# A change to a kernel

A Trainium2 kernel in raw Bass. Each change is traced through the code before it is run; then its result is given, and at the end why.

## The inputs

From the reference program:

~~~python
D_MODEL = 1024
BATCH = 1
SEQ = 256
DEPTH = 2
GRID_W = 64
CTX_LEN = 256
N_MIXERS = 3
Q_BLOCK = 128
ROPE_THETA = 10000.0
NORM_EPS = 1e-6
N_MOD = 6
MLA_HEADS = 8
MLA_Q_LORA = 512
MLA_KV_LORA = 256
MLA_NOPE = 128
MLA_ROPE = 64
MLA_V = 128
CONV_WIDTH = 3
CONV_DIM = D_MODEL
GQA_HEADS = 16
GQA_KV_HEADS = 8
GQA_HEAD_DIM = 128
MOE_GROUPS = 4
MOE_EXPERTS_PER_GROUP = 8
MOE_EXPERTS = MOE_GROUPS * MOE_EXPERTS_PER_GROUP
MOE_TOP_K = 2
MOE_FF = 512
MOE_BLOCK = 128
HEAD_DIM = 64
ATTN_Q_HEADS = D_MODEL // (2 * HEAD_DIM)
ATTN_KV_HEADS = max(1, ATTN_Q_HEADS // 4)
RET_HEADS = D_MODEL // (2 * HEAD_DIM)
ATTN_WIDTH = ATTN_Q_HEADS * HEAD_DIM
KV_WIDTH = ATTN_KV_HEADS * HEAD_DIM
RET_WIDTH = RET_HEADS * HEAD_DIM
MIX_WIDTH = ATTN_WIDTH + RET_WIDTH
IN_WIDTH = ATTN_WIDTH + 2 * KV_WIDTH + 4 * RET_WIDTH
WINDOW = 128
ATTN_BLOCK = 128
RET_CHUNK = 128
RET_THETA = 10000.0
D_FF = ((8 * D_MODEL // 3 + 127) // 128) * 128
LN_EPS = 1e-5
GN_EPS = 1e-6
def setup_inputs(seed=0):
    out = dict(first_inputs(seed))
    for name, value in second_inputs(seed + 1).items():
        if name != "x":
            out[name + "_2"] = value
    return out
def setup_inputs(seed=0):
    import zlib
    import numpy as np
    out = dict(_drawn_inputs(seed))
    spreads = {}
    factors = {'mla_g_q': 8.0,
     'mla_g_kv': 6.688,
     'moe_b_group': 12.473,
     'attn_sinks_2': 37.618,
     'norm_ffn_g': 3.768,
     'moe_b_expert': 6.032}
    for name, (base, spread) in spreads.items():
        noise = np.random.default_rng([zlib.crc32(name.encode()), seed]).standard_normal(out[name].shape)
        drawn = base * np.exp(spread * noise) if base else spread * noise
        out[name] = __import__('jax').numpy.asarray(drawn.astype(out[name].dtype))
    for name, factor in factors.items():
        out[name] = (out[name] * factor).astype(out[name].dtype)
    return out
~~~

## The kernel

This version passes the check below. Parts that the changes do not touch are left out, as marked.

~~~python
from contextlib import ExitStack
import concourse.bass as bass
import numpy as np
from concourse import mybir
F32 = mybir.dt.float32
F32R = mybir.dt.float32r
I32 = mybir.dt.int32
ACT = mybir.ActivationFunctionType
ALU = mybir.AluOpType
X = mybir.AxisListType.X
P = 128
D = 1024
KD = D // P
TL = 256
TA = 512
# ... lines 16 to 18 left out
NOPE, ROPE, DV = 128, 64, 128
# ... lines 20 to 28 left out
LAYERS = 2
D_FF = 2816
FFT = D_FF // P
HD = 64
AH, AKV, RH = 8, 2, 8
ALPHA = (2 * LAYERS) ** 0.25
LN_EPS, GN_EPS = 1e-5, 1e-6
MASKED = -1e30
RING = 6
SLOT = 4096
RING_2 = 4
UNIT = 1024
UNITS = (RING - RING_2) * SLOT // (2 * UNIT)
MIXER_UNITS = 4 * 5 + KD
CONV_AHEAD = 3
FFN_UNITS = 2 * FFT + KD * 3
# ... lines 45 to 51 left out
    before = np.triu(np.ones((P, P), f), 1)
# ... lines 53 to 90 left out
    own = np.where(q >= k, 0.0, MASKED).astype(f)
    prev = np.where(q - k + P < P, 0.0, MASKED).astype(f)
    mask = np.concatenate([own, prev, own], axis=1)
    log_gamma = np.log1p(-np.exp2(-5.0 - np.arange(RH, dtype=f))).astype(f)
    diff = np.arange(TL, dtype=f)[None, :] - np.arange(P, dtype=f)[:, None]
    decay = [np.where(diff >= 0, np.exp(np.maximum(diff, 0.0) * g), 0.0).astype(f) for g in log_gamma]
    mix = np.concatenate([np.cos(a), np.sin(a), np.cos(r), np.sin(r), turn_a, turn_r, head_mean, mask,
                          ones / f(D)] + decay, axis=1).astype(f)
    return base, mla, mix
VEC = {}
VEC_WIDTH = 0
for _name, _width in (("cond", 2 * KD), ("b_mod", 2 * 48), ("norm_mix", 2 * KD), ("norm_ffn", 2 * KD),
                      ("final", KD), ("g_q", 4), ("g_kv", 2), ("conv", 3 * KD), ("ln", LAYERS * 6 * KD),
                      ("router", 2 * KD * 36), ("router_bias", 2 * 36), ("sinks", LAYERS * AH)):
    VEC[_name] = VEC_WIDTH
    VEC_WIDTH += _width
ACT_PER_LAYER = 0
DVE_PER_LAYER = 75
SPLITS_PER_LAYER = 2 * FFN_UNITS + MIXER_UNITS
assert SPLITS_PER_LAYER % UNITS == 0
class Signal:
    def __init__(self, sem, base=0, per_turn=0):
        self.sem, self.base, self.n, self.per_turn = sem, base, base, per_turn
class Lane:
    def __init__(self, eng, line, spare):
        self.eng, self.line, self.spare, self.turn, self.last = eng, line, spare, None, None
    def wait(self, signal, value):
        value += signal.base
        if self.turn is not None and signal.per_turn:
            value = self.turn * signal.per_turn + value
        self.eng.wait_ge(signal.sem, value)
    def inc(self, ins, signal=None):
        signal = signal or self.line
        ins.then_inc(signal.sem, 1)
        signal.n += 1
        self.last = (signal, signal.n - signal.base)
    def join(self):
        self.wait(*self.last)
    def settle(self):
        self.eng.sem_inc(self.spare.sem, 1)
def program(nc, xT, vec, base_c, mla_c, mix_c, w, out):
    ctx = ExitStack()
    with ctx:
# ... lines 134 to 143 left out
        def shared(name, count, turns=0):
            if name not in reused:
                reused[name] = [ctx.enter_context(nc.semaphore(name)), 0]
            sem, base = reused[name]
            reused[name][1] += count
            return Signal(sem, base, count * turns)
        ring_at = used_bytes[0]
        ring = sb("ring", [P, RING, SLOT])
        XT = sb("XT", [P, KD, TA])
# ... lines 153 to 162 left out
        ps = ctx.enter_context(nc.psum_tensor("ps", [P, 8, 512], F32))
# ... lines 164 to 187 left out
        loop_line = {"act": sig("loop_line_act", ACT_PER_LAYER), "dve": sig("loop_line_dve", DVE_PER_LAYER)}
        loads, frees, arrivals, place_of, before = [], [], [], [], []
# ... lines 190 to 192 left out
        def plan(src, shape, freed_by):
# ... lines 194 to 207 left out
            signal, value, turn = (*freed_by, 0)[:3]
            frees.append((signal.sem, signal.base + signal.per_turn * turn + value))
# ... lines 210 to 212 left out
        def slot_ready(L, n, later=0):
# ... lines 214 to 216 left out
        def begin(L, name):
            s = counters[name]
            if s:
                value = 3 * s
                if L.turn is not None:
                    value = L.turn * (3 * PER_LAYER_STAGES) + value
                L.eng.wait_ge(stages_done.sem, value)
                if L.turn is not None:
                    L.settle()
        def end(L, name):
            if L.last:
                L.join()
            L.eng.sem_inc(stages_done.sem, 1)
            counters[name] += 1
        def high(ap):
            return ap.bitcast(F32)
        FOLD = sb("FOLD", [P, 2])
        COND = place("COND", [P, KD, 32], F32, arena_at)
        class Mod:
            def __init__(self, l):
# ... lines 237 to 241 left out
                for signal in (self.rows, self.rows_kept, self.turned):
                    signal.per_turn = 6
# ... lines 244 to 247 left out
            def weights(self, s):
                return slot(self.first + s).rearrange("p (k n) -> p k n", k=KD)
            def pe(self, L):
                begin(L, "pe")
                L.wait(self.cond, 2)
                with L.eng.Fori(0, 2) as turn:
# ... lines 254 to 264 left out
                    for s in range(6):
# ... lines 266 to 271 left out
                        for i in range(2):
                            for j in range(4):
                                k = 2 * j + i
                                mm = L.eng.matmul(ps[32 * j:32 * (j + 1), 1 + s % 2, :], COND[:, k, :], self.weights(s)[:, k, :],
# ... lines 276 to 282 left out
            def act(self, L):
                begin(L, "act")
                L.wait(self.cond, 1)
                L.inc(L.eng.activation(COND[:, :, 0:2], vcol("cond", 2 * KD).rearrange("p (k a) -> p k a", a=2), ACT.Silu), self.cond)
                with L.eng.Fori(0, 2) as turn:
                    L.turn = turn
                    for s in range(6):
# ... lines 290 to 292 left out
                        L.inc(L.eng.copy(RS[:, s % 2, :], ps[:, 1 + s % 2, :]), self.rows_kept)
                L.turn, L.last = None, (self.rows_kept, 12)
                end(L, "act")
            def dve(self, L):
# ... lines 297 to 301 left out
                with L.eng.Fori(0, 2) as turn:
# ... lines 303 to 305 left out
                    L.eng.tensor_tensor(mod[:, half, :], ps[:, 0, 0:48].rearrange("p (c a) -> p c a", a=2),
                                        b[:, half].unsqueeze(2).to_broadcast([P, 24, 2]),
                                        ALU.add).then_inc(self.kept.sem, 1)
                L.turn = None
                L.last = (self.kept, 3)
                L.join()
                for which, name in enumerate(("norm_mix", "norm_ffn")):
                    g = vcol(name, KD, KD * self.l).unsqueeze(2).to_broadcast([P, KD, 2])
                    at = KD * (3 * which + 1)
                    L.inc(L.eng.scalar_tensor_tensor(out=gain[:, which], in0=mod[:, at:at + KD, :], scalar=1.0,
                                                     in1=g, op0=ALU.add, op1=ALU.mult))
# ... lines 317 to 320 left out
        def stream_high(L, made, k, signals):
            L.wait(made, k + 1)
            L.inc(L.eng.copy(XS[:, 0, k, :], XT[:, k, 0:TL]), signals[0])
        def stream_low(L, k, signals):
            L.wait(signals[0], k + 1)
            L.inc(L.eng.tensor_tensor(XS[:, 1, k, :], XT[:, k, 0:TL], high(XS[:, 0, k, :]), ALU.subtract), signals[1])
        class Norm:
# ... lines 328 to 345 left out
            def act(self, L):
# ... lines 347 to 350 left out
                for k in range(0, KD, 2):
                    L.inc(L.eng.activation(A[:, k, 0:T], XT[:, k, 0:T], ACT.Square), self.sq_act)
                if self is norms[2]:
                    for i in range(CONV_AHEAD):
                        conv.round_weights(L, i)
                if self is norms[4]:
                    for u in range(2):
                        ffns[0].round_weights(L, u)
                L.wait(self.var, 1)
                L.inc(L.eng.activation(RS[:, 0, 0:T], RS[:, 0, 0:T], ACT.Sqrt), self.std)
                if self is norms[4]:
                    for u in range(2, UNITS):
                        ffns[0].round_weights(L, u)
                if self.which < 2:
                    gain, mod = GAIN[self.l], MOD[self.l]
                    for k in range(KD):
# ... lines 367 to 371 left out
                        if self is norms[2] and k:
                            conv.round_stream(L, k - 1)
                    if self is norms[2]:
# ... lines 375 to 379 left out
            def dve(self, L):
# ... lines 381 to 384 left out
                for k in range(1, KD, 2):
                    L.inc(L.eng.tensor_tensor(A[:, k, 0:T], XT[:, k, 0:T], XT[:, k, 0:T], ALU.mult), self.sq_dve)
                if self is norms[2]:
                    for i in range(CONV_AHEAD):
                        conv.split_weights(L, i)
                L.wait(self.sums, 1)
                L.inc(L.eng.tensor_scalar(RS[:, 0, 0:T], ps[:, 6, 0:T], 1.0 / D, NORM_EPS, ALU.mult, ALU.add), self.var)
                if self is norms[4]:
                    for u in range(2):
                        ffns[0].split_weights(L, u)
                L.wait(self.std, 1)
                L.inc(L.eng.reciprocal(RS[:, 0, 0:T], RS[:, 0, 0:T]))
                L.join()
                for k in range(KD):
                    if self.which < 2:
                        L.inc(L.eng.tensor_tensor(A[:, k, 0:T], XT[:, k, 0:T], RS[:, 0, 0:T], ALU.mult), self.scaled)
                        if self is norms[2] and k >= 2:
                            conv.split_stream(L, k - 2)
                    else:
                        L.inc(L.eng.scalar_tensor_tensor(out=XT[:, k, 0:T], in0=XT[:, k, 0:T],
# ... lines 405 to 408 left out
                if self is norms[2]:
                    for k in (KD - 2, KD - 1):
                        conv.split_stream(L, k)
                if self.which == 2:
                    for k in (KD - 2, KD - 1):
                        stream_low(L, k, self.split)
                    for u in range(2, UNITS):
                        ffns[0].split_weights(L, u)
                end(L, "dve")
        class LayerNorm:
# ... lines 419 to 430 left out
            def mean_tile(self, L, added, k, value=None):
# ... lines 432 to 434 left out
                mm = L.eng.matmul(ps[:, self.banks[0], 0:TL], MEAN, XT[:, k, 0:TL], start=k == 0, stop=k == KD - 1)
# ... lines 436 to 443 left out
            def act(self, L):
# ... lines 445 to 449 left out
                for k in range(KD):
                    L.wait(self.scaled, k + 1)
                    L.inc(L.eng.activation(XT[:, k, 0:TL], XT[:, k, 0:TL], ACT.Identity,
# ... lines 453 to 457 left out
            def dve(self, L):
                L.wait(self.mean, 1)
                for k in range(KD):
                    L.inc(L.eng.tensor_tensor(LN_TILES[:, k, 0:TL], XT[:, k, 0:TL], ps[:, self.banks[0], 0:TL], ALU.subtract), self.centred)
                if self.next:
                    stage, later = self.next
                    stage.split_weights(L, UNITS - 1, later)
                L.wait(self.sums, 1)
                L.inc(L.eng.tensor_scalar(RS[:, 0, 0:TL], ps[:, self.banks[1], 0:TL], LN_EPS / ALPHA ** 2, None, ALU.add), self.var)
                L.wait(self.std, 1)
                L.inc(L.eng.reciprocal(RS[:, 0, 0:TL], RS[:, 0, 0:TL]))
                L.join()
                for k in range(KD):
                    L.inc(L.eng.scalar_tensor_tensor(out=XT[:, k, 0:TL], in0=LN_TILES[:, k, 0:TL],
# ... lines 472 to 494 left out
        class Mla:
# ... lines 496 to 677 left out
            def dve(self, L):
# ... lines 679 to 696 left out
                def rotate(out_ap, bank, signal, tokens):
                    out_ap, part = out_ap[0:ROPE, 0:tokens], T1[0:ROPE, 0:tokens]
# ... lines 699 to 706 left out
                for h in range(HEADS):
# ... lines 708 to 718 left out
                    for bank in range(2):
                        L.eng.wait_ge(self.turned.sem, 2 * h + bank + 1)
# ... lines 721 to 728 left out
        def gated_tile(L, l, which, tokens, ready, value, bank, m):
            L.wait(ready, value)
            for c in range(tokens // TL):
                xs = XT[:, m, c * TL:(c + 1) * TL]
# ... lines 733 to 735 left out
        class Moe:
# ... lines 737 to 820 left out
            def weights(self, a, which):
# ... lines 822 to 831 left out
            def pe(self, L):
# ... lines 833 to 877 left out
                with pe.Fori(0, EXPERTS // 2) as pair:
                    for a in range(2):
# ... lines 880 to 883 left out
                        with pe.Fori(lo, hi) as b:
# ... lines 885 to 891 left out
                            mm.then_inc(self.hidden.sem, 1)
# ... lines 893 to 922 left out
            def act(self, L):
                act, NT = L.eng, self.NT
                begin(L, "act")
                def store_rows(t):
# ... lines 927 to 929 left out
                    L.inc(act.copy(self.ROWS[t % 2], ps[:, 1 + 2 * (t % 2):3 + 2 * (t % 2), :].rearrange("p b n -> p (b n)")),
                          self.rows_kept)
                    L.join()
# ... lines 933 to 942 left out
                def keep_tokens():
                    act.copy(self.XB.rearrange("p c a -> p (c a)"), ps[:, 3, :]).then_inc(self.x_kept.sem, 1)
                act.wait_ge(self.block_turned.sem, 1)
                keep_tokens()
                with act.Fori(0, EXPERTS // 2) as pair:
                    for a in range(2):
                        lo, hi = self.range_of(act, pair, a)
                        with act.Fori(lo, hi) as b:
                            act.wait_ge(self.hidden.sem, b + 1)
                            act.activation(self.SG[CAP:P], ps[0:CAP, 0, :], ACT.Silu).then_inc(self.gated.sem, 1)
# ... lines 953 to 957 left out
                            act.copy(self.YS, ps[:, 7, :]).then_inc(self.y_kept.sem, 1)
# ... lines 959 to 966 left out
            def dve(self, L):
                v, NT, NB = L.eng, self.NT, self.NB
                begin(L, "dve")
                def lanes(ap, n):
                    return ap.to_broadcast([P, NT, n])
                def row(ap, n):
                    return ap.unsqueeze(1).to_broadcast([P, NT, n])
                def step(ins, signal=None):
                    L.inc(ins, signal)
                    L.join()
                def first_of_largest(values, n, cand, one_hot):
                    step(v.tensor_reduce(self.M1[:, :, 0], values, X, ALU.max))
                    step(v.tensor_tensor(cand, values, lanes(self.M1, n), ALU.is_ge))
                    step(v.scalar_tensor_tensor(out=cand, in0=cand, scalar=-64.0, in1=row(IOTA[:, 0:n], n),
                                                op0=ALU.mult, op1=ALU.add))
                    step(v.tensor_reduce(self.M1[:, :, 0], cand, X, ALU.min))
                    step(v.tensor_tensor(one_hot, cand, lanes(self.M1, n), ALU.is_equal))
                def softmax(values, out_ap, n, turn):
                    step(v.tensor_reduce(self.M1[:, :, 0], values, X, ALU.max))
                    step(v.tensor_tensor(out_ap, values, lanes(self.M1, n), ALU.subtract), self.less_max)
                    L.wait(self.exps, turn)
                    step(v.tensor_reduce(self.M1[:, :, 0], out_ap, X, ALU.add))
                    step(v.reciprocal(self.M2[:, :, 0], self.M1[:, :, 0]))
                    step(v.tensor_tensor(out_ap, out_ap, lanes(self.M2, n), ALU.mult))
                def pick(out_ap, values, weights, n):
                    t = self.TMP[:, :, 0:n]
                    step(v.tensor_tensor(t, values, weights, ALU.mult))
                    step(v.tensor_reduce(out_ap[:, :, 0], t, X, ALU.add))
# ... lines 995 to 1000 left out
                step(v.tensor_tensor(self.GB, self.GP, row(bias[:, 0:GROUPS], GROUPS), ALU.add))
# ... lines 1002 to 1005 left out
                group4 = self.OG.unsqueeze(3).to_broadcast([P, NT, GROUPS, PER_GROUP])
                for o, values in ((self.EL, self.LOG[:, :, GROUPS:36].rearrange("p t (g j) -> p t g j", g=GROUPS)),
                                  (self.EB, bias[:, GROUPS:36].rearrange("p (g j) -> p g j", g=GROUPS).unsqueeze(1)
                                   .to_broadcast([P, NT, GROUPS, PER_GROUP]))):
                    step(v.tensor_tensor(by_group, values, group4, ALU.mult))
                    step(v.tensor_reduce(o, by_expert, X, ALU.add))
                softmax(self.EL, self.ES, PER_GROUP, 2)
                step(v.tensor_tensor(self.EB, self.ES, self.EB, ALU.add))
                for c in range(2):
                    first_of_largest(self.EB, PER_GROUP, self.CE, self.OE[c])
                    pick(self.WT[c], self.ES, self.OE[c], PER_GROUP)
                    step(v.scalar_tensor_tensor(out=self.EB, in0=self.OE[c], scalar=MASKED, in1=self.EB, op0=ALU.mult, op1=ALU.add))
                    step(v.tensor_tensor(self.O32[c].rearrange("p t (g j) -> p t g j", g=GROUPS),
                                         self.OE[c].unsqueeze(2).to_broadcast([P, NT, GROUPS, PER_GROUP]), group4, ALU.mult))
                step(v.tensor_tensor(self.BOTH, self.O32[0], self.O32[1], ALU.add), self.chosen)
                step(v.tensor_tensor(self.WS, self.WT[0], self.WT[1], ALU.add))
# ... lines 1022 to 1027 left out
                step(v.tensor_scalar(self.NBLK[0:EXPERTS, :], self.CNT[0:EXPERTS, :], float(CAP), 1.0, ALU.is_gt, ALU.add))
                for r in range(2, -(-self.T // CAP)):
                    step(v.scalar_tensor_tensor(out=self.NBLK[0:EXPERTS, :], in0=self.CNT[0:EXPERTS, :], scalar=float(r * CAP),
                                                in1=self.NBLK[0:EXPERTS, :], op0=ALU.is_gt, op1=ALU.add))
# ... lines 1032 to 1035 left out
                for c in range(2):
                    step(v.tensor_tensor(self.TMP, ps[:, 5, 0:32 * NT].rearrange("p (t e) -> p t e", t=NT), self.O32[c], ALU.mult))
                    step(v.tensor_reduce(self.RANK[c][:, :, 0], self.TMP, X, ALU.add))
                    pick(self.BLK[c], row(self.FIRST[:, 0:EXPERTS], EXPERTS), self.O32[c], EXPERTS)
                    step(v.tensor_scalar(self.QUOT[c], self.RANK[c], float(CAP), None, ALU.is_ge))
                    for r in range(2, -(-self.T // CAP)):
                        step(v.scalar_tensor_tensor(out=self.QUOT[c], in0=self.RANK[c], scalar=float(r * CAP), in1=self.QUOT[c],
                                                    op0=ALU.is_ge, op1=ALU.add))
                    step(v.tensor_tensor(self.BLK[c], self.BLK[c], self.QUOT[c], ALU.add))
                    step(v.scalar_tensor_tensor(out=self.RANK[c], in0=self.QUOT[c], scalar=-float(CAP), in1=self.RANK[c],
                                                op0=ALU.mult, op1=ALU.add))
                for t in range(NT):
                    for c in range(2):
                        L.inc(v.tensor_scalar(self.AT_PLACE[t][c].rearrange("p (j a) -> p j a", j=2),
                                              IOTA[:, 0:CAP].unsqueeze(1).to_broadcast([P, 2, CAP]),
# ... lines 1051 to 1058 left out
                step(v.tensor_scalar(self.TAB, tab, 2.0, HALF_ROW, ALU.mult, ALU.add))
                step(v.tensor_tensor(self.TAB, self.TAB, self.EMPTY, ALU.add))
# ... lines 1061 to 1069 left out
                def make_sum(t):
# ... lines 1071 to 1075 left out
                    L.inc(v.scalar_tensor_tensor(out=o, in0=self.PAIRS[t % 2][:, 1, :], scalar=self.WT[1][:, t, :],
                                                 in1=o, op0=ALU.mult, op1=ALU.add), self.sum_made)
                make_sum(0)
                for t in range(NT):
# ... lines 1080 to 1082 left out
                    for k in range(KD):
                        xs = XT[:, k, t * P:(t + 1) * P]
                        ins = v.scalar_tensor_tensor(out=xs, in0=self.sum_by_features(t, k),
                                                     scalar=MOD[self.l][:, 5 * KD + k, t * P // TL:t * P // TL + 1], in1=xs,
                                                     op0=ALU.mult, op1=ALU.add)
# ... lines 1088 to 1133 left out
        CONV_WS = place("CONV_WS", [P, 2, UNITS, UNIT], F32R, conv_at)
        CONV_XS = place("CONV_XS", [P, 2, KD, TL], F32R, conv_at + 4 * 2 * UNITS * UNIT)
        assert conv_at + 4 * (2 * UNITS * UNIT + 2 * KD * TL) <= arena_at + 4 * ARENA_W
        CONV_BS = place("CONV_BS", [P, 2, KD, TL], F32R, A_at)
        class Conv:
# ... lines 1139 to 1154 left out
            def parts(self, i):
                return [CONV_WS[:, j, i % UNITS, :].rearrange("p (k n) -> p k n", k=KD) for j in range(2)]
            def round_stream(self, L, k):
                L.wait(norms[2].done, k + 1)
                L.inc(L.eng.copy(CONV_XS[:, 0, k, :], A[:, k, 0:TL]), self.x_high)
            def split_stream(self, L, k):
                L.eng.wait_ge(self.x_high.sem, k + 1)
                L.inc(L.eng.tensor_tensor(CONV_XS[:, 1, k, :], A[:, k, 0:TL], high(CONV_XS[:, 0, k, :]), ALU.subtract), self.x_split)
            def round_weights(self, L, i):
                if i % 4 == 0:
                    slot_ready(L, self.slots[i // 4])
                if i >= UNITS:
                    L.eng.wait_ge(self.tiles.sem, i - UNITS + 1)
                L.inc(L.eng.copy(self.parts(i)[0], self.unit(i)), self.w_high)
            def split_weights(self, L, i):
                L.wait(self.w_high, i + 1)
                high_part, low_part = self.parts(i)
                L.inc(L.eng.tensor_tensor(low_part, self.unit(i), high(high_part), ALU.subtract), self.w_split)
            def pe(self, L):
                pe = L.eng
                for i in range(4 * KD):
# ... lines 1176 to 1182 left out
                    moving = CONV_XS if i < self.y_first else CONV_BS
                    high_part, low_part = self.parts(i)
                    for k in range(KD):
# ... lines 1186 to 1190 left out
                        pe.matmul(o, high_part[:, k, :], moving[:, 0, k, :], start=k == 0, stop=False)
                        pe.matmul(o, high_part[:, k, :], moving[:, 1, k, :], start=False, stop=False)
                        mm = pe.matmul(o, low_part[:, k, :], moving[:, 0, k, :], start=False, stop=k == KD - 1)
                    L.inc(mm, self.tiles)
                end(L, "pe")
            def act(self, L):
                act = L.eng
                begin(L, "act")
                for i in range(CONV_AHEAD, UNITS):
                    self.round_weights(L, i)
                for i in range(4 * KD):
                    part, t = i // 4, i % 4
                    if i < self.y_first and part % 3 == 0:
# ... lines 1204 to 1206 left out
                        L.inc(act.copy(CG[:, t, :], ps[:, i % 8, 0:TL]), self.gate_in)
                    if i + UNITS < 4 * KD:
                        self.round_weights(L, i + UNITS)
                    if i < self.y_first and part % 3 == 2:
                        m = 4 * (part // 3) + t
                        L.eng.wait_ge(self.kept.sem, 8 * (part // 3) + 4 + t + 1)
                        L.inc(act.copy(CONV_BS[:, 0, m, :], BZ[:, m, :]), self.x_high)
                end(L, "act")
            def dve(self, L):
# ... lines 1216 to 1220 left out
                for i in range(CONV_AHEAD, UNITS):
                    self.split_weights(L, i)
                def split_gated(m):
                    L.eng.wait_ge(self.x_high.sem, KD + m + 1)
                    L.inc(v.tensor_tensor(CONV_BS[:, 1, m, :], BZ[:, m, :], high(CONV_BS[:, 0, m, :]), ALU.subtract), self.x_split)
                for i in range(4 * KD):
# ... lines 1227 to 1237 left out
                    if i + UNITS < 4 * KD:
                        self.split_weights(L, i + UNITS)
                    if kind == 1:
                        L.join()
                        L.inc(v.tensor_scalar(CZ[:, t, :], CU[:, t, 0:TL], taps[:, 0, m:m + 1], None, ALU.mult))
                        for j in (1, 2):
                            L.join()
                            L.inc(v.scalar_tensor_tensor(out=CZ[:, t, :], in0=CU[:, t, j:j + TL], scalar=taps[:, j, m:m + 1],
                                                         in1=CZ[:, t, :], op0=ALU.mult, op1=ALU.add))
                        L.join()
# ... lines 1248 to 1270 left out
        HS = place("HS", [P, 2, FFT, TL], F32R, heads_at)
        YS = place("YS", [P, KD, 2, TL], F32R, ys_at)
        XS = place("XS", [P, 2, KD, TL], F32R, A_at)
        WS = place("WS", [P, 2, UNITS, UNIT], F32R, ring_at + 4 * RING_2 * SLOT)
        after_hidden = 2 * FFT * TL
        SA, HF = ([arena[:, after_hidden + (2 * j + i) * TL:after_hidden + (2 * j + i + 1) * TL] for i in range(2)] for j in range(2))
        MIXC = take(4 * TL + 3 * P + 3 * P + P + RH * TL)
        Y, O4, O2 = (A[:, 2 * i:2 * i + 2, :].rearrange("p k t -> p (k t)").rearrange("p (m t) -> p m t", m=4) for i in range(3))
        COS_A, SIN_A, COS_R, SIN_R = (MIXC[:, i * TL:(i + 1) * TL] for i in range(4))
        TURN_A, TURN_R, HEAD_MEAN = (MIXC[:, 4 * TL + i * P:4 * TL + (i + 1) * P] for i in range(3))
        MASK = MIXC[:, 4 * TL + 3 * P:4 * TL + 6 * P]
        MEAN = MIXC[:, 4 * TL + 6 * P:4 * TL + 7 * P]
        DECAY = MIXC[:, 4 * TL + 7 * P:].rearrange("p (h t) -> p h t", h=RH)
        LNP = sb("LNP", [P, 6 * KD + 2 * AH])
        SINK, SINK_LESS = LNP[:, 6 * KD:6 * KD + AH], LNP[:, 6 * KD + AH:]
        class Ffn:
            def __init__(self, ln, use, gu, dn):
                self.ln, self.gu, self.dn = ln, gu, dn
                self.w_high = shared("split_high", FFN_UNITS)
                self.w_split = shared("split_ready", FFN_UNITS)
                self.w_used = shared("split_used", FFN_UNITS)
                for signal in (self.w_high, self.w_split, self.w_used):
                    signal.per_turn = SPLITS_PER_LAYER
                self.x_split = stream_split(2 * use, 1)[1]
                self.silu = shared("ffn_silu", FFT, 2)
                self.hidden = shared("ffn_hidden", FFT, 2)
                self.h_high = shared("ffn_h_high", FFT, 2)
                self.h_split = shared("ffn_h_split", FFT, 2)
                self.y_added = shared("ffn_y_added", KD, 2)
            def plan(self, l):
                gu = w[self.gu][l].rearrange("(k p) (a n) -> p k a n", p=P, a=2)
                first = len(loads)
                for s in range(FFT // 2):
                    plan(gu[:, :, :, 2 * P * s:2 * P * (s + 1)], (KD, 2, 2 * P), (self.w_split, 4 * s + 4, l))
                for m in range(KD):
                    plan(columns(w[self.dn][l], P * m, P * (m + 1)), (FFT, P), (self.w_split, 2 * FFT + 3 * m + 3, l))
                if l == 0:
                    self.first = first
            def unit(self, u):
                if u < 2 * FFT:
                    f, a = u // 2, u % 2
                    n = self.first + f // 2
                    wv = slot(n).rearrange("p (k a n) -> p k a n", k=KD, a=2)
                    return n, wv[:, :, a, f % 2 * P:(f % 2 + 1) * P], range(KD)
                m, third = (u - 2 * FFT) // 3, (u - 2 * FFT) % 3
                n = self.first + FFT // 2 + m
                tiles = range(KD * third, min(KD * (third + 1), FFT))
                wv = slot(n)[:, 0:FFT * P].rearrange("p (k n) -> p k n", k=FFT)
                return n, wv[:, tiles.start:tiles.stop, :], tiles
            def parts(self, u):
                count = len(self.unit(u)[2])
                return [WS[:, j, u % UNITS, 0:count * P].rearrange("p (k n) -> p k n", k=count) for j in range(2)]
            def units_used(self, L, count):
                L.wait(self.w_used, count + UNITS)
            def round_weights(self, L, u, later=0):
                n, source, _ = self.unit(u)
                slot_ready(L, n, later)
                self.units_used(L, u + 1 - UNITS + later * SPLITS_PER_LAYER)
                L.inc(L.eng.copy(self.parts(u)[0], source), self.w_high)
            def split_weights(self, L, u, later=0):
                wh, wl = self.parts(u)
                L.wait(self.w_high, u + 1 + later * SPLITS_PER_LAYER)
                L.inc(L.eng.tensor_tensor(wl, self.unit(u)[1], high(wh), ALU.subtract), self.w_split)
            def pe(self, L):
                def products(u, out_ap, moving):
                    L.wait(self.w_split, u + 1)
                    wh, wl = self.parts(u)
                    tiles = self.unit(u)[2]
                    total = KD if u < 2 * FFT else FFT
                    for i, k in enumerate(tiles):
                        if u < 2:
# ... lines 1342 to 1350 stand in the diff
                        L.wait(self.hidden, f - 1)
                    for a in range(2):
                        products(2 * f + a, ps[:, 2 * (f % 2) + a, 0:TL], XS)
                for m in range(KD):
                    if m >= 2:
                        L.wait(self.y_added, m - 1)
                    for third in range(3):
                        products(2 * FFT + 3 * m + third, ps[:, 4 + m % 2, 0:TL], HS)
                    if m >= 1:
                        self.ln.mean_tile(L, self.y_added, m - 1)
                self.ln.mean_tile(L, self.y_added, KD - 1)
                end(L, "pe")
            def act(self, L):
                act = L.eng
                def round_weights(u):
                    if u < FFN_UNITS:
                        self.round_weights(L, u)
                for f in range(FFT):
                    round_weights(UNITS + 2 * f)
                    self.units_used(L, 2 * f + 1)
                    if f >= 2:
                        L.wait(self.hidden, f - 1)
                    L.inc(act.activation(SA[f % 2], ps[:, 2 * (f % 2), 0:TL], ACT.Silu), self.silu)
                    round_weights(UNITS + 2 * f + 1)
                    L.wait(self.hidden, f + 1)
                    L.inc(act.copy(HS[:, 0, f, :], HF[f % 2]), self.h_high)
                for u in range(UNITS + 2 * FFT, FFN_UNITS):
                    round_weights(u)
                stage, later = self.next
                for u in range(UNITS):
                    stage.round_weights(L, u, later)
                end(L, "act")
            def dve(self, L):
                v = L.eng
                def split_weights(u):
                    if u < FFN_UNITS:
                        self.split_weights(L, u)
                for f in range(FFT):
                    split_weights(UNITS + 2 * f)
                    L.wait(self.silu, f + 1)
                    self.units_used(L, 2 * f + 2)
                    if f >= 2:
                        L.wait(self.h_split, f - 1)
                    L.inc(v.tensor_tensor(HF[f % 2], SA[f % 2], ps[:, 2 * (f % 2) + 1, 0:TL], ALU.mult), self.hidden)
                    split_weights(UNITS + 2 * f + 1)
                    L.wait(self.h_high, f + 1)
                    L.inc(v.tensor_tensor(HS[:, 1, f, :], HF[f % 2], high(HS[:, 0, f, :]), ALU.subtract), self.h_split)
                stage, later = self.next
                for m in range(KD):
                    for third in range(3):
                        split_weights(2 * FFT + UNITS + 3 * m + third)
                    if m >= KD - 2:
                        stage.split_weights(L, m - (KD - 2), later)
                    self.units_used(L, 2 * FFT + 3 * m + 3)
                    L.inc(v.scalar_tensor_tensor(out=XT[:, m, 0:TL], in0=ps[:, 4 + m % 2, 0:TL], scalar=0.5 / ALPHA,
                                                 in1=XT[:, m, 0:TL], op0=ALU.mult, op1=ALU.add), self.y_added)
                for u in range(2, UNITS - 1):
                    stage.split_weights(L, u, later)
                end(L, "dve")
        VALUE_UNIT, GATE_UNIT, Y_UNIT, B_UNIT = 12, 16, 20, 24
        class Mixer:
            ROTATED = ([("ka", 0)] + [("qa", t) for t in range(4)] + [("qr", t) for t in range(4)] + [("kr", t) for t in range(4)])
            VALUE_STEP, GATE_STEP, STEPS = 13, 17, 21
            PAIRS = 4
            def __init__(self, ln):
                self.ln = ln
                self.w_high = shared("split_high", MIXER_UNITS)
                self.w_split = shared("split_ready", MIXER_UNITS)
                self.w_used = shared("split_used", MIXER_UNITS)
                for signal in (self.w_high, self.w_split, self.w_used):
                    signal.per_turn = SPLITS_PER_LAYER
                self.x_high, self.x_split = stream_split(1, 1)
                self.key_tile = sig("mix_key_tile", 1)
# ... lines 1424 to 1450 left out
                self.y_added = sig("mix_y_added", 4)
# ... lines 1452 to 1464 left out
            def weights(self, j, width):
                return slot(self.first + j)[:, 0:KD * width].rearrange("p (k n) -> p k n", k=KD)
            def unit(self, u):
                if u >= Y_UNIT:
                    j, half = 6 + (u - Y_UNIT) % 4, (u - Y_UNIT) // 4
                    return self.first + j, self.weights(j, 256)[:, 4 * half:4 * half + 4, :]
                j, t = (0, 2, 3, 4, 5)[u // 4], u % 4
                wv = self.weights(j, 512)
                return self.first + j, wv[:, 2 * t:2 * t + 2, :] if j == 4 else wv[:, :, t * P:(t + 1) * P]
            def parts(self, u):
                count = 2 if VALUE_UNIT <= u < GATE_UNIT else 4 if u >= Y_UNIT else KD
                return [WS[:, j, u % UNITS, :].rearrange("p (k n) -> p k n", k=count) for j in range(2)]
            def units_used(self, L, count):
                L.wait(self.w_used, count + UNITS)
            def round_weights(self, L, u, later=0):
                n, source = self.unit(u)
                slot_ready(L, n, later)
                self.units_used(L, u + 1 - UNITS + later * SPLITS_PER_LAYER)
                L.inc(L.eng.copy(self.parts(u)[0], source), self.w_high)
            def split_weights(self, L, u, later=0):
                high_part, low_part = self.parts(u)
                L.wait(self.w_high, u + 1 + later * SPLITS_PER_LAYER)
                L.inc(L.eng.tensor_tensor(low_part, self.unit(u)[1], high(high_part), ALU.subtract), self.w_split)
# ... lines 1488 to 1503 left out
            def pe(self, L):
                pe = L.eng
                def products(u, out_ap, x_ready=None):
                    L.wait(self.w_split, u + 1)
                    high_part, low_part = self.parts(u)
                    for k in range(KD):
                        if x_ready:
                            L.wait(x_ready, k + 1)
                        for weights, x in ((high_part, 0), (high_part, 1), (low_part, 0)):
                            mm = pe.matmul(out_ap, weights[:, k, :], XS[:, x, k, :], start=k == 0 and x == 0 and weights is high_part,
                                           stop=k == KD - 1 and weights is low_part)
                    L.inc(mm, self.w_used)
                def project(i):
                    if i >= 2:
                        L.wait(self.raw, i - 1)
                    if i:
                        products(self.unit_of(i), self.tile(i), self.x_split if i == 1 else None)
                        return
                    slot_ready(L, self.first + 1)
                    wv = self.weights(1, 256)
                    for k in range(KD):
                        L.wait(self.x_high, k + 1)
                        mm = pe.matmul(self.tile(i), wv[:, k, 0:P], XT[:, k, 0:TL], start=k == 0, stop=k == KD - 1)
# ... lines 1527 to 1532 left out
                def window_values():
                    wv = self.weights(1, 256)[:, :, P:2 * P]
                    for t in range(2):
                        for k in range(KD):
                            mm = pe.matmul(ps[:, 5 + t, 0:P], XT[:, k, t * P:(t + 1) * P], wv[:, k, :], start=k == 0, stop=k == KD - 1)
                        L.inc(mm, self.values)
                def retention_values(q):
# ... lines 1540 to 1544 left out
                    for t in range(2):
                        for i in range(2):
                            k = 2 * q + i
                            for weights, x in ((high_part, 0), (high_part, 1), (low_part, 0)):
                                mm = pe.matmul(ps[:, 5 + t, :], XS[:, x, k, t * P:(t + 1) * P], weights[:, i, :],
                                               start=k == 0 and x == 0 and weights is high_part,
                                               stop=k == KD - 1 and weights is low_part)
# ... lines 1552 to 1554 left out
                def gate(t):
# ... lines 1556 to 1559 left out
                    products(GATE_UNIT + t, self.tile(13 + t))
# ... lines 1561 to 1653 left out
                def y_products(m, k, last=False):
# ... lines 1655 to 1657 left out
                    for weights, x in ((high_part, 0), (high_part, 1), (low_part, 0)):
                        mm = pe.matmul(self.y_tile(m), weights[:, k - first, cols], YS[:, k, x, :],
                                       start=m % 2 == 0 and k == 0 and x == 0 and weights is high_part,
                                       stop=m % 2 == 1 and k == KD - 1 and weights is low_part)
# ... lines 1662 to 1698 left out
                for m in range(KD):
# ... lines 1700 to 1702 left out
                    if m % 2:
                        L.inc(mm, self.w_used)
                        if m > 1:
                            for k in (m - 3, m - 2):
                                self.ln.mean_tile(L, self.y_added, k, k // 2 + 1)
                for k in (KD - 2, KD - 1):
                    self.ln.mean_tile(L, self.y_added, k, k // 2 + 1)
                end(L, "pe")
            def act(self, L):
                act = L.eng
                begin(L, "act")
                def keep_raw(i):
                    part, u = self.ROTATED[i][0], self.unit_of(i)
                    if u is None:
                        L.wait(self.key_tile, 1)
                    else:
                        self.units_used(L, u + 1)
# ... lines 1720 to 1723 left out
                    if u is not None:
                        self.round_weights(L, u + UNITS)
# ... lines 1726 to 1732 left out
                def keep_probs(p):
# ... lines 1734 to 1736 left out
                    L.inc(act.copy(PT, self.pair_tiles()), self.p_kept)
                def round_out(p):
                    L.wait(self.outs, p + 1)
                    L.inc(act.copy(YS[:, p, 0, :], self.pair_out()), self.y_high)
                for i in range(self.STEPS):
                    if i < self.VALUE_STEP:
                        keep_raw(i)
                    elif i < self.GATE_STEP:
                        self.round_weights(L, GATE_UNIT + i - self.VALUE_STEP)
                    else:
                        t = i - self.GATE_STEP
                        if t == 0:
                            L.wait(self.values, 3)
                            self.units_used(L, GATE_UNIT)
                            for b in range(2):
                                L.inc(act.copy(VR[:, b, :], ps[:, 5 + b, :]), self.values_kept)
                        self.units_used(L, GATE_UNIT + t + 1)
                        L.inc(act.copy(GR[:, t, :], self.tile(13 + t)), self.gates_kept)
                        self.round_weights(L, Y_UNIT + t)
                    if i == 5:
                        L.wait(self.values, 2)
                        L.inc(act.copy(VA, ps[:, 5:7, 0:P]), self.values_kept)
# ... lines 1759 to 1766 left out
                def keep_out(m):
                    L.wait(self.r_outs, m + 1)
                    L.inc(act.copy(O4[:, m, :], self.retained()), self.r_outs_kept)
# ... lines 1770 to 1775 left out
                def round_gated(m):
                    L.wait(self.y_ready, m + 1)
                    L.inc(act.copy(YS[:, 4 + m, 0, :], Y[:, m, :]), self.y_high)
# ... lines 1779 to 1803 left out
            def dve(self, L):
# ... lines 1805 to 1921 left out
                for i in range(4):
                    self.units_used(L, B_UNIT + i + 1)
                    xs = XT[:, 2 * i:2 * i + 2, 0:TL]
# ... lines 1925 to 1965 left out
        def _(sp):
# ... lines 1967 to 1974 left out
            while n < len(loads):
                moe = next((m for m in moes if m.first == n - RING), None)
                if moe is None:
                    load(n)
                    n += 1
                    if n == RING:
                        sp.dma_start(XT[:, :, :], xT).then_inc(x_in.sem, 16)
# ... lines 1982 to 2003 left out
            sp.dma_start(out, XT[:, :, 0:TL]).then_inc(const_in.sem, 16)
# ... lines 2005 to 2026 left out
        def _(pe):
            L = Lane(pe, line["pe"], spare)
            pe.sem_inc(ffns[0].w_used.sem, UNITS)
# ... lines 2030 to 2056 left out
WEIGHTS = ["w_mod", "mla_w_dq", "mla_w_uq", "mla_w_dkv", "mla_w_ukv", "mla_w_o", "conv_w_in", "conv_w_out",
# ... lines 2058 to 2081 left out
def kernel(**inputs):
# ... lines 2083 to 2093 left out
    weights = {name: given("in_" + name, inputs[name]) for name in WEIGHTS}
# ... lines 2095 to 2099 left out
~~~

## The check

Each version is built for the chip and then run in the instruction-level simulator with its race detector on. The run must end, and the outputs must be finite and agree with the reference within bounds. A version can fail by a data race, a semaphore race, a deadlock, NaN or inf, wrong values, a read of memory that it has not written, or a refusal by the build. The simulator fills memory that was never written with NaN and refuses most reads of bytes that still belong to an earlier tile.

## Change 1, to the kernel above

~~~diff
--- before.py
+++ after.py
@@ -1342,9 +1342,8 @@
                             L.wait(self.x_split, k + 1)
                         elif 2 * FFT <= u < 2 * FFT + 3:
                             L.wait(self.h_split, k + 1)
-                        for weights, j in ((wh, 0), (wh, 1), (wl, 0)):
-                            mm = L.eng.matmul(out_ap, weights[:, i, :], moving[:, j, k, :], start=k == 0 and weights is wh and j == 0,
-                                              stop=k == total - 1 and weights is wl)
+                        L.eng.matmul(out_ap.unsqueeze(1).to_broadcast([P, 2, TL]), wh[:, i, :], moving[:, :, k, :], start=k == 0, stop=False)
+                        mm = L.eng.matmul(out_ap, wl[:, i, :], moving[:, 0, k, :], start=False, stop=k == total - 1)
                     L.inc(mm, self.w_used)
                 for f in range(FFT):
                     if f >= 2:
~~~

### Trace

1. The diff has one hunk, inside `products(u, out_ap, moving)` of `Ffn.pe`.
   - Removed: three matmuls per k tile, (wh, moving 0), (wh, moving 1), (wl, moving 0), each with 256 output columns.
   - Added: one matmul of `wh[:, i, :]` with `moving[:, :, k, :]` into `out_ap.unsqueeze(1).to_broadcast([P, 2, TL])`, `start=k == 0, stop=False`.
   - Added: one matmul of `wl[:, i, :]` with `moving[:, 0, k, :]`, `start=False, stop=k == total - 1`.
   - Touched: XS, HS and WS, and PSUM banks 0 to 3 for gate/up and 4 and 5 for down. No semaphore or pool changes.

2. Shapes. XS is `[P, 2, KD, TL]`, so `XS[:, :, k, :]` is 128 x 2 x 256 with a half step of 8*256 = 2048 elements. HS is `[P, 2, FFT, TL]`, giving a step of 22*256 = 5632. Both steps stay inside one partition row and fit a 16-bit step field. Moving columns are 2*256 = 512, the limit for one matmul. Both operands are F32R, as before. The output names 256 distinct fp32 columns, 1 KiB, in one 2 KiB bank. Size and placement close.

3. Are both halves ready? For u < 2 the wait is `L.wait(self.x_split, k + 1)`. `stream_low` waits `L.wait(signals[0], k + 1)` before writing the low half, so x_split k+1 implies that the high half of tile k exists. For down units 44 to 46, `L.wait(self.h_split, k + 1)` follows the split of HS tile k, which itself waited `L.wait(self.h_high, f + 1)`. Later units read tiles already waited for. This closes with those two lines.

4. Is slot release intact? `L.inc(mm, self.w_used)` is attached to the last wl matmul. The Trainium skill on TensorE states that matmuls start and complete in program order, so this increment covers the merged matmul too. There is still one increment per unit: 44 + 24 = 68 = FFN_UNITS. `units_used(L, count)` still finds its counts, so neither deadlock nor early WS reuse arises. Readers of banks 0 to 5 wait for the same values.

5. Accumulation, first trip: u = 0, k = 0, bank 0. The output has a step of 0 over a count of 2, so column n is named by moving column n (high half) and moving column 256+n (low half). The intended result is wh·xh + wh·xl. Does one instruction add its own two contributions when `start=True`? The Trainium skill's PSUM page says that a `first_mm` matmul clears the zero region's bits, then sets bits for the addressed elements "while overwriting Matmul output data directly into the PSUM element". Overwriting is a property of the whole instruction: the flag-0 rule that consults the bit is not the one applied. The visit for 256+n therefore overwrites the visit for n, leaving wh·xl alone. The next matmul, with start=False, adds wl·xh. The dominant term wh·xh of tile 0 is gone.

6. Middle trip: u = 0, k = 4, start=False. Bits are set in bank 0. If each visit adds to PSUM in turn, both halves arrive. If the instruction's output is applied as one read, add and write over the repeated pattern, only one half survives. The Trainium skill does not say which for a matmul naming an element twice. This trip is therefore open, but it cannot restore tile 0.

7. Last trips. For u = 43, k = 7 ends with the wl matmul and stop=True; stop has no effect on data. For down, m = 7, third = 0 covers k = 0 to 7 with start at k = 0; third = 1 covers 8 to 15 and third = 2 covers 16 to 21, without start. Tile 0 again loses wh·hh. Gate, up and down outputs each lose one main product, in both layers.

8. Size of the error. `high(...)` minus rounding makes xl and hl small remainders, so the lost term is a full contribution: one tile in 8 for gate/up and one in 22 for down. `HF` is the product of two damaged results and is added into XT with scalar 0.5/ALPHA. Layer normalisation keeps this finite but does not remove it. No NaN source appears: all 256 columns are written at k = 0.

9. Could the build refuse the zero-step output? The operand keeps dim 0 as its partition step and stays in one bank, and no printed rule forbids a repeated output element for TensorE. A builder check remains possible but unshown. Bank users are unchanged.

10. Weighing: waits, slots and operand sizes close. The fault that follows from the stated `first_mm` rule is step 5, met on every schedule at the first tile of every group, with step 6 possibly enlarging it. A builder refusal and an element-by-element accumulate even under start are the remaining alternatives. The forecast is finite outputs that differ from the reference.

Verdict before the run: it gives wrong values (chance of passing: 17 in 100).

### Result

The version was refused by the build.

~~~text
AssertionError: Matmult output 0 (ps): the access pattern [[4096, 128], [0, 2], [1, 256]] ([step, count] pairs, steps in elements) names some elements more than once. No semaphore wait can go between two writes of one instruction, and bass does not define which of them stays (an accumulating DMA loses additions). Name each element once, or split the instruction into several, each waiting for the one before to complete.
  line 2025, in program: @block.tensor
  line 2035, in _: s.pe(L)
  line 1352, in pe: products(2 * f + a, ps[:, 2 * (f % 2) + a, 0:TL], XS)
  line 1345, in products: L.eng.matmul(out_ap.unsqueeze(1).to_broadcast([P, 2, TL]), wh[:, i, :], moving[:, :, k, :], start=k == 0, stop=False)
~~~

## Trying a fix

The build rejects matmul output 0: pairs [4096, 128], [0, 2], [1, 256] visit each of 256 PSUM columns twice. The step 0 comes from `out_ap.unsqueeze(1).to_broadcast([P, 2, TL])`, added by the change at line 1345; line 1352 first passes it a 256-column tile of bank 0. The down calls pass the same form for banks 4 and 5, so they carry the same slip. `moving[:, :, k, :]` supplies 512 distinct inputs, so a merged matmul needs 512 distinct outputs, exactly one bank. The repair gives each half its own 256 columns, keeps the `wl` product in the first half, and adds the halves when the bank is emptied. `Silu` is nonlinear, so the gate must be added before it. Splitting the matmul in two would only restore the old code.

~~~diff
--- before.py
+++ after.py
@@ -106,5 +106,5 @@
     VEC_WIDTH += _width
 ACT_PER_LAYER = 0
-DVE_PER_LAYER = 75
+DVE_PER_LAYER = 75 + 2 * (FFT + KD)
 SPLITS_PER_LAYER = 2 * FFN_UNITS + MIXER_UNITS
 assert SPLITS_PER_LAYER % UNITS == 0
@@ -1293,5 +1293,5 @@
                     signal.per_turn = SPLITS_PER_LAYER
                 self.x_split = stream_split(2 * use, 1)[1]
-                self.silu = shared("ffn_silu", FFT, 2)
+                self.silu = shared("ffn_silu", 2 * FFT, 2)
                 self.hidden = shared("ffn_hidden", FFT, 2)
                 self.h_high = shared("ffn_h_high", FFT, 2)
@@ -1343,6 +1343,6 @@
                         elif 2 * FFT <= u < 2 * FFT + 3:
                             L.wait(self.h_split, k + 1)
-                        L.eng.matmul(out_ap.unsqueeze(1).to_broadcast([P, 2, TL]), wh[:, i, :], moving[:, :, k, :], start=k == 0, stop=False)
-                        mm = L.eng.matmul(out_ap, wl[:, i, :], moving[:, 0, k, :], start=False, stop=k == total - 1)
+                        L.eng.matmul(out_ap.rearrange("p (a n) -> p a n", a=2), wh[:, i, :], moving[:, :, k, :], start=k == 0, stop=False)
+                        mm = L.eng.matmul(out_ap[:, 0:TL], wl[:, i, :], moving[:, 0, k, :], start=False, stop=k == total - 1)
                     L.inc(mm, self.w_used)
                 for f in range(FFT):
@@ -1350,10 +1350,10 @@
                         L.wait(self.hidden, f - 1)
                     for a in range(2):
-                        products(2 * f + a, ps[:, 2 * (f % 2) + a, 0:TL], XS)
+                        products(2 * f + a, ps[:, 2 * (f % 2) + a, :], XS)
                 for m in range(KD):
                     if m >= 2:
                         L.wait(self.y_added, m - 1)
                     for third in range(3):
-                        products(2 * FFT + 3 * m + third, ps[:, 4 + m % 2, 0:TL], HS)
+                        products(2 * FFT + 3 * m + third, ps[:, 4 + m % 2, :], HS)
                     if m >= 1:
                         self.ln.mean_tile(L, self.y_added, m - 1)
@@ -1370,5 +1370,6 @@
                     if f >= 2:
                         L.wait(self.hidden, f - 1)
-                    L.inc(act.activation(SA[f % 2], ps[:, 2 * (f % 2), 0:TL], ACT.Silu), self.silu)
+                    L.wait(self.silu, 2 * f + 1)
+                    L.inc(act.activation(SA[f % 2], SA[f % 2], ACT.Silu), self.silu)
                     round_weights(UNITS + 2 * f + 1)
                     L.wait(self.hidden, f + 1)
@@ -1387,9 +1388,13 @@
                 for f in range(FFT):
                     split_weights(UNITS + 2 * f)
-                    L.wait(self.silu, f + 1)
-                    self.units_used(L, 2 * f + 2)
+                    self.units_used(L, 2 * f + 1)
                     if f >= 2:
                         L.wait(self.h_split, f - 1)
-                    L.inc(v.tensor_tensor(HF[f % 2], SA[f % 2], ps[:, 2 * (f % 2) + 1, 0:TL], ALU.mult), self.hidden)
+                    L.inc(v.tensor_reduce(SA[f % 2], ps[:, 2 * (f % 2), :].rearrange("p (a n) -> p n a", a=2), X, ALU.add), self.silu)
+                    self.units_used(L, 2 * f + 2)
+                    L.inc(v.tensor_reduce(HF[f % 2], ps[:, 2 * (f % 2) + 1, :].rearrange("p (a n) -> p n a", a=2), X, ALU.add))
+                    L.join()
+                    L.wait(self.silu, 2 * f + 2)
+                    L.inc(v.tensor_tensor(HF[f % 2], SA[f % 2], HF[f % 2], ALU.mult), self.hidden)
                     split_weights(UNITS + 2 * f + 1)
                     L.wait(self.h_high, f + 1)
@@ -1403,4 +1408,7 @@
                     self.units_used(L, 2 * FFT + 3 * m + 3)
                     L.inc(v.scalar_tensor_tensor(out=XT[:, m, 0:TL], in0=ps[:, 4 + m % 2, 0:TL], scalar=0.5 / ALPHA,
+                                                 in1=XT[:, m, 0:TL], op0=ALU.mult, op1=ALU.add))
+                    L.join()
+                    L.inc(v.scalar_tensor_tensor(out=XT[:, m, 0:TL], in0=ps[:, 4 + m % 2, TL:2 * TL], scalar=0.5 / ALPHA,
                                                  in1=XT[:, m, 0:TL], op0=ALU.mult, op1=ALU.add), self.y_added)
                 for u in range(2, UNITS - 1):
~~~

Every merged matmul now names 512 distinct columns of one bank, and `start` covers both halves. `silu` alternates between the Vector sum and the Scalar activation, 44 counts per use. The Vector line gains 22 + 8 counts per use, 60 per layer, making 135. Bank release still follows `hidden` and `y_added`. The risks are left-out code that depends on those counts or on the upper columns, and the permuted reduction; the mixer's bank sharing supports a single `stop`. Chance of passing: 77 in 100.

The patched version passed the check.

The run confirms that outputs with 512 distinct columns pass the build and that the new counts, waits and sums pass the check; it was not run on a chip. The patch cures the fault for the check and keeps the merged `wh` matmul. It gives up a direct hand-over: `Silu` now waits for a Vector sum, and each down tile takes two additions with a join between them. No hunk was tested alone.

## Why change 1 failed

The rule that decides the case is the builder's, stated in its message: one instruction names each output element once, since no wait can go between two of its writes. It applies while the program is traced, so neither waits nor accumulation flags matter. Before the change three separate matmuls wrote the tile, each naming its 256 columns once, and the sum was formed across instructions.

On a chip. The build refuses this version, so no program exists and nothing reaches a chip.

The trace in hindsight. Step 9 went wrong. It said "no printed rule forbids a repeated output element for TensorE" and let that carry the verdict to wrong values, although step 5 had already found that "column n is named by moving column n (high half) and moving column 256+n (low half)". The printed code shows the warning sign: `to_broadcast([P, 2, TL])` stands as the output, whereas the printed kernel's `to_broadcast` calls stand as inputs. The Trainium skill's page on DMA says of a DMA destination to name each element once, which was reason to weigh a builder check first.

Step 5 also claimed too much. Its quoted `first_mm` text speaks of overwriting the addressed elements; that a second visit within the same instruction overwrites the first, "leaving wh·xl alone", is an inference, and steps 7 and 8 rest on it. No run shows those values. Step 6 left the same question open for start=False. Step 8 also misstates the data path: `HF` is not added into XT; it is split into HS, and the down products of HS in banks 4 and 5 are what is added with scalar 0.5/ALPHA. The counts in steps 2 to 4 (2048, 5632, 512 columns, 68 units) hold.

To carry over. When a change reshapes the output of an instruction, write out its [step, count] pairs and ask whether any element is named more than once, by a step of 0 with a count above 1 or by rows that overlap. If one is, expect a builder refusal before reasoning about accumulated values. A broadcast input is a different case.
